# A change to a kernel

A Trainium2 kernel in raw Bass. Each change is traced through the code before it is run; then its result is given, and at the end why.

## The inputs

From the reference program:

~~~python
D_MODEL = 1024
BATCH = 1
SEQ = 512
DEPTH = 2
CTX_LEN = 256
GRID_W = 64
N_MOD = 9
D_FF = 2816
POOL_WINDOWS = (2, 4, 8, 16)
POOL_GROUP = 64
POOL_WIDTH = POOL_GROUP * len(POOL_WINDOWS)
MLA_HEADS = 4
MLA_NOPE = 64
MLA_ROPE = 32
MLA_V = 64
MLA_Q_RANK = 384
MLA_KV_RANK = 256
MLA_WIDTH = MLA_HEADS * MLA_V
DIFF_HEADS = 4
DIFF_DIM = 64
DIFF_V = 2 * DIFF_DIM
DIFF_WIDTH = DIFF_HEADS * DIFF_V
MIX_WIDTH = POOL_WIDTH + MLA_WIDTH + DIFF_WIDTH
IN_POOL = POOL_WIDTH
IN_MLA = MLA_Q_RANK + MLA_KV_RANK + MLA_ROPE
IN_DIFF = 3 * DIFF_HEADS * 2 * DIFF_DIM
IN_WIDTH = IN_POOL + IN_MLA + IN_DIFF
ROPE_BASE = 10000.0
Q_BLOCK = 128
EPS = 1e-6
kernel_name = "hymba_pool_mla_diff_macaron"
F32 = jnp.float32
_drawn_inputs = setup_inputs
def setup_inputs(seed: int = 0) -> dict:
    key = jax.random.key(seed)
    ks = iter(jax.random.split(key, 32))
    def nrm(shape, scale):
        return jax.random.normal(next(ks), shape, F32) * scale
    def gain(shape):
        return 1.0 + nrm(shape, 0.02)
    L = DEPTH
    return {
        "x": nrm((BATCH, SEQ, D_MODEL), 1.0),
        "c": nrm((BATCH, D_MODEL), 1.0),
        "ctx": nrm((BATCH, CTX_LEN, D_MODEL), 1.0),
        "c_ctx": nrm((D_MODEL,), 1.0),
        "w_mod": nrm((L, D_MODEL, N_MOD * D_MODEL), 0.5 * D_MODEL ** -0.5),
        "b_mod": nrm((L, N_MOD * D_MODEL), 0.01),
        "ffn1_norm": gain((L, D_MODEL)),
        "ffn1_w1": nrm((L, D_MODEL, D_FF), D_MODEL ** -0.5),
        "ffn1_w3": nrm((L, D_MODEL, D_FF), D_MODEL ** -0.5),
        "ffn1_w2": nrm((L, D_FF, D_MODEL), D_FF ** -0.5),
        "mix_norm": gain((L, D_MODEL)),
        "w_in": nrm((L, D_MODEL, IN_WIDTH), D_MODEL ** -0.5),
        "w_out": nrm((L, MIX_WIDTH, D_MODEL), MIX_WIDTH ** -0.5),
        "pool_w": nrm((L, len(POOL_WINDOWS), POOL_GROUP, POOL_GROUP), POOL_GROUP ** -0.5),
        "pool_scale": 1.0 + nrm((L, POOL_WIDTH), 0.1),
        "mla_q_norm": gain((L, MLA_Q_RANK)),
        "mla_w_uq": nrm((L, MLA_Q_RANK, MLA_HEADS * (MLA_NOPE + MLA_ROPE)), MLA_Q_RANK ** -0.5),
        "mla_kv_norm": gain((L, MLA_KV_RANK)),
        "mla_w_ukv": nrm((L, MLA_KV_RANK, MLA_HEADS * (MLA_NOPE + MLA_V)), MLA_KV_RANK ** -0.5),
        "diff_lambda": nrm((L, 4, DIFF_DIM), 0.1),
        "diff_subln": gain((L, DIFF_V)),
        "ffn2_norm": gain((L, D_MODEL)),
        "ffn2_w1": nrm((L, D_MODEL, D_FF), D_MODEL ** -0.5),
        "ffn2_w3": nrm((L, D_MODEL, D_FF), D_MODEL ** -0.5),
        "ffn2_w2": nrm((L, D_FF, D_MODEL), D_FF ** -0.5),
        "final_norm": gain((D_MODEL,)),
    }
def setup_inputs(seed=0):
    import zlib
    import numpy as np
    out = dict(_drawn_inputs(seed))
    spreads = {}
    factors = {'b_mod': 3.601,
     'ffn1_norm': 8.0,
     'mix_norm': 8.0,
     'pool_scale': 2.881,
     'mla_q_norm': 8.0,
     'mla_w_uq': 3.284,
     'mla_kv_norm': 8.0,
     'diff_lambda': 8.0,
     'diff_subln': 42.873,
     'ffn2_norm': 8.0,
     'final_norm': 7.956}
    for name, (base, spread) in spreads.items():
        noise = np.random.default_rng([zlib.crc32(name.encode()), seed]).standard_normal(out[name].shape)
        drawn = base * np.exp(spread * noise) if base else spread * noise
        out[name] = __import__('jax').numpy.asarray(drawn.astype(out[name].dtype))
    for name, factor in factors.items():
        out[name] = (out[name] * factor).astype(out[name].dtype)
    return out
~~~

## The kernel

This version passes the check below. Parts that the changes do not touch are left out, as marked.

~~~python
import math
from contextlib import ExitStack
import numpy as np
import concourse.bass as bass
from concourse import mybir
P = 128
D, SEQ, CTX, DEPTH = 1024, 512, 256, 2
TOK = SEQ + CTX
BLK = 512
TAIL = 320
SHIFT_AT = TOK
GRID_W = 64
# ... lines 13 to 15 left out
KD = D // P
# ... lines 17 to 23 left out
DDIM = 64
# ... lines 25 to 31 left out
UNITS_MOD = N_MOD * KD
PRO_UNITS = 2 * KD
MOD_T = 2
MOD_W = MOD_T * P
MOD_CUT = 6
LAG = 4
# ... lines 38 to 40 left out
SC_DIFF = DDIM ** -0.5
LAM_INIT = [0.8 - 0.6 * math.exp(-0.3 * i) for i in range(DEPTH)]
G_FFN1, G_MIX, G_FFN2, G_POOL, G_QN, G_KVN, G_SUB, G_LAYER = 0, 8, 16, 24, 26, 29, 31, 32
G_FINAL = DEPTH * G_LAYER
G_ROWS = G_FINAL + KD
# ... lines 46 to 49 left out
AX = mybir.AxisListType
def plan_sweeps():
    sweeps, base = [], 0
    def add(layer, what, n, kt, ctx, arg=0):
        nonlocal base
        sweeps.append(dict(layer=layer, what=what, n=n, kt=kt, ctx=ctx, arg=arg, base=base))
        base += n
    for i in range(DEPTH):
        more = i < DEPTH - 1
        for ffn in ("ffn1", "ffn2"):
            both = (ffn == "ffn1" or more,) * 2
            for g in range(GROUPS):
                add(i, ffn + "_up", FG, KD, both, g)
                add(i, ffn + "_down", KD // 2, FG, both, g)
            if ffn == "ffn1":
                add(i, "in", 2, KD, (more, more), 0)
                add(i, "in", 1, KD, (more, True), 4)
                add(i, "in", 1, KD, (True, True), 6)
                add(i, "in", 2, KD, (more, more), 8)
                add(i, "in", 4, KD, (True, True), 12)
                add(i, "out", KD // 2, KD, (more, more))
    for w in sweeps:
        w["to"] = next((v for v in sweeps if v["base"] > w["base"] and starts_norm(v)), None) if ends_step(w) else None
    return sweeps
def mod_tile(w):
    if w["layer"] == 0 and w["what"].startswith("ffn"):
        return PRO_UNITS + MOD_T * sum(v["n"] for v in plan_sweeps() if v["base"] < w["base"] and v["layer"] == 0
                                       and v["what"].startswith("ffn"))
    if w["layer"] == 1 and w["what"] == "ffn1_down" and w["arg"] == 0:
        return DEPTH * UNITS_MOD - MOD_T * w["n"]
    return None
# ... lines 81 to 100 left out
    return sum(1 for task in TASKS[:count] if task[2] == who)
# ... lines 102 to 106 left out
N_IN = sum(w["n"] for w in plan_sweeps() if w["layer"] == 0 and w["what"] == "in")
def units_before(w, what):
# ... lines 109 to 115 stand in the diff
N_COUNTS = ROWS + GRID_W + CTX
def build(nc, t, out):
    SWEEPS = plan_sweeps()
    with ExitStack() as stack:
        def sb(name, cols, dt=F32, parts=P):
            return stack.enter_context(nc.sbuf_tensor(name, [parts, cols], dt))
        def sem(name):
            return stack.enter_context(nc.semaphore(name))
        def overlay(*specs):
            with ExitStack() as s:
                return [s.enter_context(nc.sbuf_tensor(n, [P, c], dt)) for n, c, dt in specs]
# ... lines 127 to 130 left out
        ident = sb("ident", P)
        ones = sb("ones", P)
        fold = sb("fold", 32)
        mod = sb("mod", DEPTH * UNITS_MOD * 2)
        b_mod = sb("b_mod", DEPTH * UNITS_MOD)
        gains = sb("gains", G_ROWS)
        silu_c = sb("silu_c", KD * 2)
        scale_a = sb("scale_a", KD * 2)
        bias = [sb(f"bias{i}", 2) for i in range(2)]
        gate = sb("gate", KD * 2)
        neg_lam = sb("neg_lam", DEPTH)
        lam_sum = sb("lam_sum", 2 * DEPTH)
        lam_exp = sb("lam_exp", 2 * DEPTH)
        sub_gain = sb("sub_gain", DEPTH)
# ... lines 145 to 152 left out
        act_buf, hid_buf, sq = buf[0], buf[1], buf[2:4]
# ... lines 154 to 158 left out
        mod_w, mod_acc, *mod_part = overlay(("mod_w", KD * MOD_W, F32), ("mod_acc", 2 * MOD_W, F32),
                                            ("mod_part0", FG * 8 * MOD_T, F32), ("mod_part1", FG * 8 * MOD_T, F32))
# ... lines 161 to 167 stand in the diff
            ("pool_rows_lo", 2 * TOK, F32), ("cos_d", SEQ, F32), ("sin_d", SEQ, F32), ("perm_d", P, F32),
            ("perm_m", P, F32))
# ... lines 170 to 179 stand in the diff
        pair = [stack.enter_context(nc.psum_tensor(f"pair{i}", [P, 1024], F32)) for i in range(4)]
        raw_full = [sem(f"raw_full{s}") for s in range(2)]
# ... lines 182 to 184 left out
        pair_free = [sem(f"pair_free{s}") for s in range(2)]
        krope_full = sem("krope_full")
        c_full = sem("c_full")
# ... lines 188 to 199 stand in the diff
        xt_out = [sem("xt_out_act"), sem("xt_out_dve")]
        lam_ready = sem("lam_ready")
        fold_full = sem("fold_full")
# ... lines 203 to 205 left out
        mod_done = sem("mod_done")
        mod_out = sem("mod_out")
# ... lines 208 to 215 left out
        shift_ready = sem("shift_ready")
        nhi_ready = sem("nhi_ready")
        n_ready = sem("n_ready")
# ... lines 219 to 280 left out
        def norm_width(w):
            return TOK if w["what"] == "in" else width(w, 1)
        def is_krope(w, s):
            return w["what"] == "in" and w["arg"] == 6 and s == 1
        def width(w, s):
            return TOK if w["ctx"][s] else SEQ
        def tile(tensor, k, n=TOK, at=0):
            return tensor[:, bass.ds(k * TOK + at, n)]
# ... lines 289 to 299 stand in the diff
            L = w["layer"]
            chunk, gain = {"ffn1_up": (0, G_FFN1), "in": (3, G_MIX), "ffn2_up": (6, G_FFN2)}[w["what"]]
            return mod_col(L, chunk), L * G_LAYER + gain
# ... lines 303 to 324 left out
        def _(sp):
# ... lines 326 to 332 left out
            for a in range(TOK // P):
                src = t["x"][0][a * P:(a + 1) * P, :] if a < SEQ // P else t["ctx"][0][a * P - SEQ:(a + 1) * P - SEQ, :]
                sp.dma_start(x_tok[:, a * D:(a + 1) * D], src).then_inc(x_full, 16)
            for L in range(DEPTH):
                small(rows[0:UNITS_MOD, L * P:(L + 1) * P], as_rows(t["b_mod"][L]))
                for name, col in (("ffn1_norm", G_FFN1), ("mix_norm", G_MIX), ("ffn2_norm", G_FFN2),
# ... lines 339 to 341 left out
                    r0 = L * G_LAYER + col
                    small(rows[r0:r0 + v.shape[0], 2 * P:3 * P], v)
            small(rows[G_FINAL:G_ROWS, 2 * P:3 * P], as_rows(t["final_norm"]))
# ... lines 345 to 354 stand in the diff
                dst = raw_w[s][:, 0:w["kt"] * P].rearrange("p (k c) -> p k c", c=P)
# ... lines 356 to 360 left out
                else:
                    sp.dma_start(dst, cols(w, i, s)).then_inc(raw_full[s], 16)
            def load_mod(w, i, before, L):
                if w["layer"] == 0 and w["what"] == "ffn2_up" and w["arg"] == 0 and isinstance(i, int):
                    sp.wait_ge(pv_diff, N_STEPS[0])
                if not (isinstance(before, int) and before == 0):
                    sp.wait_ge(mod_sum, 2 * KD * before)
                src = t["w_mod"][L].rearrange("(k p) c -> p k c", p=P)
                sp.dma_start(mod_w[:, :].rearrange("p (k c) -> p k c", k=KD),
                             src[:, :, bass.ds((mod_tile(w) - L * UNITS_MOD + MOD_T * i) * P, MOD_W)]).then_inc(mod_full, 16)
            batches = 0
            for q, w in enumerate(SWEEPS):
                u0 = mod_tile(w)
# ... lines 374 to 379 stand in the diff
                for a, b in ((1, cut), (cut, w["n"])):
                    if a < b:
                        with sp.Fori(a, b) as i:
# ... lines 383 to 388 left out
                if w["what"] == "in" and w["arg"] == 0:
                    sp.dma_start(pool_inv, t["k_pool_inv"]).then_inc(counts_full, 16)
# ... lines 391 to 423 left out
        def _(pe):
            pe.wait_ge(c_full, 16 * 3)
            pe.transpose(pair[2][:, 0:2 * KD], c_rows[0:2 * KD, :], ident[0:2 * KD, 0:2 * KD]).then_inc(c_done, 1)
            for k in range(KD):
                if k == 0:
                    pe.wait_ge(x_full, 16 * (TOK // P))
                if k >= 2:
                    pe.wait_ge(xt_out[k % 2], k // 2)
# ... lines 432 to 437 left out
            for L in range(DEPTH):
                pe.transpose(pair[3][:, L * P:L * P + UNITS_MOD], rows[0:UNITS_MOD, L * P:(L + 1) * P],
                             ident[0:UNITS_MOD, 0:UNITS_MOD])
            pe.transpose(pair[3][:, 2 * P:2 * P + G_ROWS], rows[0:G_ROWS, 2 * P:3 * P], ident[0:G_ROWS, 0:G_ROWS])
# ... lines 442 to 460 stand in the diff
                    pe.wait_ge(std_ready, cnt["std"])
                pe.wait_ge(xsum_ready, KD * cnt["x"])
                for a, m in halves(w_cols):
                    pe.matmul(pair[3][:, a:a + m], ones[:, :], x_sum[:, a:a + m], start=True, stop=False)
                pe.wait_ge(xsq_ready, KD * cnt["x"])
                for a, m in halves(w_cols):
                    mm = pe.matmul(pair[3][:, a:a + m], ones[:, :], sq[1][:, a:a + m], start=False, stop=True)
                mm.then_inc(xsum_done, 1)
                cnt["std"] += 1
# ... lines 470 to 477 left out
            def values_mla(L, c):
# ... lines 479 to 487 left out
                for a in range(nk // P):
                    kt = k0 // P + a
# ... lines 490 to 504 left out
            def turn_diff(L, h, n):
# ... lines 506 to 508 left out
                elif h == 1:
                    pe.wait_ge(mla_out, sum(N_PIECES[:L + 1]))
                else:
                    pe.wait_ge(pt_mla, sum(N_STEPS[:L + 1]))
# ... lines 513 to 519 stand in the diff
                for wt, src in ((hi, src_hi), (hi, src_lo), (lo, src_hi)):
                    opens, closes = k == 0 and wt is hi and src is src_hi, k == w["kt"] - 1 and wt is lo
                    if down or w["what"] == "out":
                        for a, m in halves(width(w, s)):
# ... lines 524 to 533 stand in the diff
                if not (first and w["base"] == 0):
                    pe.wait_ge(pair_free[s], w["base"] + i)
            def norm_row(k):
                if k == 0:
                    pe.wait_ge(shift_ready, cnt["n"] // KD + 1)
                pe.wait_ge(n_ready, cnt["n"] + k + 1)
            def unit(w, i, s, first):
                open_slot(w, i, s, first)
                for k in range(w["kt"]):
                    if first and s == 0:
                        if w["what"].endswith("_down"):
                            pe.wait_ge(h_ready, cnt["h"] + k + 1)
# ... lines 546 to 551 stand in the diff
                    if n < KD:
                        norm_row(n)
                        row(w, n, 0)
                    if n == LAG:
                        if sums:
                            sum_stream(sums)
                        open_slot(w, 0, 1, True)
                    if n >= LAG:
                        row(w, n - LAG, 1)
# ... lines 561 to 592 left out
            def mod_fold(w):
                pe.wait_ge(fold_full, 16 * 4)
                pe.wait_ge(mod_folded, cnt["batch"])
                pe.wait_ge(mod_out, cnt["mod"])
                n = w["n"]
                for j in range(4):
                    mm = pe.matmul(pair[2][32 * j:32 * (j + 1), 0:2 * MOD_T * n], fold[:, :],
                                   mod_part[cnt["mod"] % 2][:, j:8 * MOD_T * n:4], start=True, stop=True)
                mm.then_inc(mod_done, 1)
                cnt["mod"] += 1
# ... lines 603 to 610 stand in the diff
                        sum_stream(norm_width(w))
                    if before is not None and mod_tile(before) is not None:
# ... lines 613 to 622 left out
            def mixer(L):
# ... lines 624 to 637 left out
                for a, (what, arg, _) in enumerate(TASKS):
# ... lines 639 to 653 left out
                    dst = task_start(a)
# ... lines 655 to 730 left out
                def values_diff(c):
# ... lines 732 to 739 left out
                    for a in range(nk // P):
                        kt = k0 // P + a
# ... lines 742 to 760 left out
            for q, w in enumerate(SWEEPS):
                if starts_norm(w):
# ... lines 763 to 773 stand in the diff
                if w["what"] == "in" and w["arg"] == 12 or w["what"].endswith("_up") and w["arg"] == 1:
                    cnt["n"] += KD
# ... lines 776 to 778 left out
            pe.wait_ge(n_ready, cnt["n"] + KD)
            for a in range(SEQ // P):
                if a < 2:
                    pe.wait_ge(pair_free[a], SWEEPS[-1]["base"] + SWEEPS[-1]["n"])
# ... lines 783 to 786 left out
                mm.then_inc(fin_done, 1)
        @block.scalar
# ... lines 789 to 800 stand in the diff
                if is_krope(w, s):
                    act.wait_ge(krope_full, 16 * (HEADS - 1) * (w["layer"] + 1))
                if not (first and w["base"] == 0):
                    act.wait_ge(unit_done[s], w["base"] + i)
                act.copy(hi_w[s][:, 0:w["kt"] * P], raw_w[s][:, 0:w["kt"] * P]).then_inc(hi_ready[s], 1)
# ... lines 806 to 815 left out
            def latent_rstd(L):
# ... lines 817 to 823 left out
                act.activation(rs_q[:, 0:m], rs_q[:, 0:m], ACT.Exp, scale=-0.5).then_inc(lat_rstd, 1)
            def square_x(i, s, w_cols):
                act.wait_ge(xsum_ready, KD * cnt["x"] + 2 * i + s)
                act.activation(sq[s][:, 0:w_cols], tile(x, 2 * i + s, w_cols), ACT.Square).then_inc(xsq_ready, 1)
            def std(src, w_cols, n):
# ... lines 829 to 831 left out
                act.wait_ge(log_ready, cnt["std"])
                act.activation(rstd[:, 0:w_cols], rstd[:, 0:w_cols], ACT.Exp, scale=-0.5).then_inc(std_ready, 1)
# ... lines 834 to 840 stand in the diff
                for e, a, m, of in blocks(w_cols):
                    ins = act.activation(n_hi[:, bass.ds(of(k), m)], tile(x, k, m, a), ACT.Identity,
                                         scale=scale_a[:, bass.ds(2 * k + e, 1)])
                ins.then_inc(nhi_ready, 1)
            def norm_x(w_cols, w):
                if w is not None:
                    if late_rows(w) and w["base"]:
                        before = [v for v in SWEEPS if v["layer"] == w["layer"] and v["what"] == "out"][0]
                        for s in range(2):
                            act.wait_ge(unit_done[s], before["base"] + before["n"])
# ... lines 851 to 854 left out
                        finish(before, before["n"] - 1, 1)
                        act.wait_ge(pair_free[0], before["base"] + before["n"])
# ... lines 857 to 874 stand in the diff
                if what.endswith("_up"):
                    if s == 0:
                        act.wait_ge(pair_free[0], n)
                        for e, (a, m) in parts:
                            ins = act.activation(act_buf[:, a:a + m], act_buf[:, a:a + m], ACT.Silu,
                                                 bias=bias[0][:, e:e + 1])
                        ins.then_inc(silu_done, 1)
                    else:
                        act.wait_ge(hid_ready, cnt["h"] + i + 1)
                        act.copy(tile(h_hi, i, width(w, 1)), hid_buf[:, 0:width(w, 1)]).then_inc(hhi_ready, 1)
# ... lines 885 to 932 left out
            def mixer(L):
# ... lines 934 to 938 left out
                for a, (what, arg, who) in enumerate(TASKS):
# ... lines 940 to 956 left out
                    else:
                        of, m = (mla_k, TOK) if what == "kn" else (mla_q, nq_all)
# ... lines 959 to 1017 left out
                act.activation(sub_sum[:, 0:n_steps], sub_sum[:, 0:n_steps], ACT.Exp, scale=-0.5).then_inc(sub_ready, 1)
                out_mla(n_steps - 1)
                high_mla(n_steps - 1)
                for h in range(HEADS):
# ... lines 1022 to 1034 stand in the diff
                    mixer(w["layer"])
                sweep(q)
# ... lines 1037 to 1039 left out
            for a in range(0, SEQ // P):
                act.wait_ge(fin_done, a + 1)
                act.copy(x_tok[:, a * D:(a + 1) * D], pair[a % 2][:, :]).then_inc(fin_out, 1)
        @block.vector
        def _(dve):
            links = 0
            def link(ins):
                nonlocal links
                links += 1
                ins.then_inc(dve_chain, 1)
# ... lines 1050 to 1055 stand in the diff
                dve.tensor_copy(tile(x, k), pair[1][:, 0:TOK]).then_inc(xt_out[1], 1)
            dve.wait_ge(cols_done, 1)
# ... lines 1058 to 1076 stand in the diff
                m = w["kt"] * P
                dve.tensor_tensor(lo_w[s][:, 0:m], raw_w[s][:, 0:m], hi_w[s][:, 0:m].bitcast(F32), ALU.subtract)\
                   .then_inc(lo_ready[s], 1)
            def clear_x():
                dve.memset(x_sum[:, :], 0.0).then_inc(xsum_ready, 1)
            def add_x(i, s, w_cols):
                dve.wait_ge(xsq_ready, KD * cnt["x"] + 2 * i + s + 1)
                dve.wait_ge(xsum_ready, KD * cnt["x"] + 2 * i + s + 1)
                dve.tensor_tensor(x_sum[:, 0:w_cols], x_sum[:, 0:w_cols], sq[s][:, 0:w_cols], ALU.add)\
                   .then_inc(xsum_ready, 1)
            def wait_rstd():
                dve.wait_ge(std_ready, cnt["std"] + 1)
                cnt["std"] += 1
            def scales(w):
                shift, gain = norm_of(w)
                dve.wait_ge(mod_out, cnt["mod"])
                for e in range(2):
                    ins = dve.scalar_tensor_tensor(out=scale_a[:, e:16:2], in0=mod[:, shift + 16 + e:shift + 32:2], scalar=1.0,
                                                   in1=gains[:, gain:gain + KD], op0=ALU.add, op1=ALU.mult)
                ins.then_inc(scale_ready, 1)
                cnt["scale"] += 1
# ... lines 1098 to 1105 stand in the diff
                    ins = dve.scalar_tensor_tensor(out=n_lo[:, bass.ds(of(k), m)], in0=tile(x, k, m, a),
                                                   scalar=scale_a[:, bass.ds(2 * k + e, 1)],
                                                   in1=n_hi[:, bass.ds(of(k), m)].bitcast(F32),
                                                   op0=ALU.mult, op1=ALU.subtract)
# ... lines 1110 to 1126 stand in the diff
                    low(0, w_cols)
                    low(1, w_cols)
                split_lo(w, 0, 1)
                if late_rows(w):
# ... lines 1131 to 1133 left out
                    if mod_tile(w) is not None:
                        mod_add(w, 0, 0, KD)
# ... lines 1136 to 1142 stand in the diff
                    if s == 1 and not (isinstance(i, int) and cnt["h"] + i == 0):
# ... lines 1144 to 1150 stand in the diff
                        for e, (a, m) in enumerate(halves(m_all)):
                            ins = dve.scalar_tensor_tensor(out=hid_buf[:, a:a + m], in0=hid_buf[:, a:a + m],
# ... lines 1153 to 1155 left out
                elif what == "in":
                    before = units_before(w, "in") + i
                    dve.wait_ge(unit_done[s], n)
                    if not (isinstance(before, int) and before == 0):
# ... lines 1160 to 1169 stand in the diff
                    for e, (a, m) in enumerate(halves(m_all)):
                        xs = tile(x, 2 * i + s, m, a)
                        ins = dve.scalar_tensor_tensor(out=xs, in0=pair[s][:, a:a + m],
                                                       scalar=gate[:, bass.ds((2 * i + s) * 2 + e, 1)], in1=xs,
                                                       op0=ALU.mult, op1=ALU.add)
                    ins.then_inc(pair_free[s], 1)
# ... lines 1176 to 1185 left out
            def latent_apply(L):
                dve.wait_ge(lat_rstd, L + 1)
                for t0, nt, gain, m, r in ((T_KV, 2, G_KVN, TOK, rs_kv), (T_Q, 3, G_QN, TOK if L < DEPTH - 1 else SEQ, rs_q)):
                    for k in range(nt):
                        g = L * G_LAYER + gain + k
                        ins = dve.scalar_tensor_tensor(out=tile(proj, t0 + k, m), in0=tile(proj, t0 + k, m),
                                                       scalar=gains[:, g:g + 1], in1=r[:, 0:m], op0=ALU.mult, op1=ALU.mult)
                    ins.then_inc(applied, 1)
            def hid_low(w, i):
                m_all = width(w, 1)
# ... lines 1196 to 1198 left out
            def mod_add(w, i, k0, k1, ahead=0):
                b = cnt["batch"] + i
                if k0 == 0:
                    dve.wait_ge(mod_full, (b + 1) * 16)
                    if not (isinstance(b, int) and b == 0):
                        dve.wait_ge(mod_folded, b)
                for k in range(k0, k1):
                    for e in range(2):
                        acc, part = mod_acc[:, e * MOD_W:(e + 1) * MOD_W], mod_w[:, k * MOD_W:(k + 1) * MOD_W]
                        gain = silu_c[:, 2 * k + e:2 * k + e + 1]
                        if k == 0:
                            ins = dve.tensor_scalar(acc, part, gain, None, ALU.mult)
                        else:
                            dve.wait_ge(mod_sum, 2 * KD * b + 2 * k + e - 1)
                            ins = dve.scalar_tensor_tensor(out=acc, in0=part, scalar=gain, in1=acc,
                                                           op0=ALU.mult, op1=ALU.add)
                        ins.then_inc(mod_sum, 1)
                if k1 < KD:
                    return
                dve.wait_ge(mod_sum, 2 * KD * (b + 1))
                at = i * (8 * MOD_T)
                dve.tensor_reduce(mod_part[(cnt["mod"] + ahead) % 2][:, bass.ds(at, 8 * MOD_T)],
                                  mod_acc[:, :].rearrange("p (j f) -> p j f", f=32), AX.X, ALU.add,
                                  apply_transpose=True).then_inc(mod_folded, 1)
            def mod_evict(w):
# ... lines 1224 to 1228 left out
                bias = b_mod[:, u:u + MOD_T * n].rearrange("p (b m) -> p b m", m=MOD_T)
                for e in range(2):
                    ins = dve.tensor_tensor(cols_of[:, :, :, e], sums[:, :, e, :], bias, ALU.add)
# ... lines 1232 to 1293 left out
            def rotate(L, a, arg, nq_all):
# ... lines 1295 to 1300 left out
                ins = dve.tensor_tensor(src, buf[0][:, 0:SEQ], buf[1][:, 0:SEQ], ALU.add)
# ... lines 1302 to 1406 left out
        def _(pool):
            links = 0
            def link(ins):
                nonlocal links
                links += 1
                ins.then_inc(pool_chain, 1)
                pool.wait_ge(pool_chain, links)
            def window_sums(length, view, g):
                src, dst = pool_a, pool_b
                for level in range(1, 2 * g + 3):
                    parts = slice(64, P) if level == 2 * g + 2 else slice(0, P)
                    lo, hi = 1 << (level - 1), length - (0, 0, 1, 3, 8)[level]
# ... lines 1419 to 1421 left out
                    src, dst = dst, src
# ... lines 1423 to 1434 left out
            for L in range(DEPTH):
# ... lines 1436 to 1440 left out
                for g in range(2):
# ... lines 1442 to 1455 left out
                    ins = pool.tensor_tensor(tile(proj, g, SEQ), pool_c[:, :], tile(proj, g, SEQ), ALU.subtract)
                    if L < DEPTH - 1:
# ... lines 1458 to 1464 left out
                        ins = pool.tensor_tensor(tile(proj, g, CTX, SEQ), pool_c[:, 0:CTX], tile(proj, g, CTX, SEQ),
# ... lines 1466 to 1507 left out
~~~

## The check

Each version is built for the chip and then run in the instruction-level simulator with its race detector on. The run must end, and the outputs must be finite and agree with the reference within bounds. A version can fail by a data race, a semaphore race, a deadlock, NaN or inf, wrong values, a read of memory that it has not written, or a refusal by the build. The simulator fills memory that was never written with NaN and refuses most reads of bytes that still belong to an earlier tile. The race detector takes semaphore waits and drains, with what follows from them, as order. Queue order serves between TensorE's matmuls and transposes, except in the row-tile case below; on another engine it does not order a compute instruction's write after an earlier compute instruction's read, whatever the distance. It also counts as data races, when nothing orders them, two engines on one PSUM bank and 32-partition quadrant, reads included; two matmuls from different row tiles of one tiling mode into one bank and quadrant; and two Pool instructions in which different Q7 cores both read or both write the same 16 partitions, the cores being counted from each operand's start partition. A wait on an engine's compute instruction covers its earlier compute instructions. Most reads of SBUF or PSUM bytes last written under another tensor's name are refused, padding included.

## Change 1, to the kernel above

~~~diff
--- before.py
+++ after.py
@@ -109,7 +109,7 @@
     return sum(v["n"] for v in plan_sweeps() if v["base"] < w["base"] and v["what"].endswith(what))
 def mods_before(L):
     first = next(w["base"] for w in plan_sweeps() if w["layer"] == L and w["what"] == "in")
-    return 1 + sum(1 for v in plan_sweeps() if v["base"] < first and mod_tile(v) is not None)
+    return 2 + sum(1 for v in plan_sweeps() if v["base"] < first and mod_tile(v) is not None)
 def late_rows(w):
     return w["base"] == 0 or w["what"] == "ffn2_up"
 N_SMALL = 4 + 7 * DEPTH
@@ -161,7 +161,7 @@
         pool_a, pool_b = overlay(("pool_a", 2 * TOK, F32), ("pool_b", 2 * TOK, F32))
         v_tok = sb("v_tok", (TOK // P) * 512)
         sb("to_line", 160)
-        pro_w1, mod_rows = overlay(("pro_w1", KD * D, F32), ("mod_rows", 2 * D, F32))
+        pro_scale, = overlay(("pro_scale", KD * D, F32))
         (_, wq_n, wq_r, _, mla_x, wk_n, wk_v, cos_m, sin_m, _, cos_d, sin_d, perm_d, perm_m) = overlay(
             ("pool_rows_hi", 2 * TOK, F32), ("wq_n", 3 * 256, F32), ("wq_r", 3 * P, F32), ("rest_hi", 3 * P, F32),
             ("mla_x", 2 * TOK, F32), ("wk_n", 512, F32), ("wk_v", 512, F32), ("cos_m", SEQ, F32), ("sin_m", SEQ, F32),
@@ -170,10 +170,11 @@
         n_hi = sb("n_hi", N_COLS, F32R)
         n_lo = sb("n_lo", N_COLS, F32R)
         proj, v_mla = overlay(("proj", T_IN * TOK, F32), ("v_mla", (TOK // P) * 256, F32))
-        x_tok, pro_w2, c_rows, rows, lam_row = overlay(("x_tok", (TOK // P) * D, F32), ("pro_w2", KD * D, F32),
-                                               ("c_rows", P, F32),
-                                               ("rows", 3 * P, F32), ("lam_row", DEPTH * 4 * DDIM, F32))
-        lam_prod = sq[0]
+        x_tok, pro_shift, c_rows, rows, lam_row, silu_wide = overlay(
+            ("x_tok", (TOK // P) * D, F32), ("pro_shift", KD * D, F32), ("c_rows", P, F32), ("rows", 3 * P, F32),
+            ("lam_row", DEPTH * 4 * DDIM, F32), ("silu_wide", KD * 32, F32))
+        mod_rows = [x_tok[:, m * D:(m + 1) * D] for m in range(2)]
+        lam_prod = x_tok[:, 2 * D:2 * D + TOK]
         h_hi = sb("h_hi", FG * TOK, F32R)
         h_lo = sb("h_lo", FG * TOK, F32R)
         pt_d, pt_m, squares = (proj[:, (T_DV + i) * TOK:(T_DV + i + 1) * TOK] for i in range(3))
@@ -188,12 +189,15 @@
         c_done = sem("c_done")
         small_full = sem("small_full")
         x_full = sem("x_full")
-        pro_full = [sem("pro_full0"), sem("pro_full1")]
+        pro_full = [[sem(f"pro_full_shift{r}") for r in range(2)],
+                    [sem(f"pro_full_scale{r}") for r in range(2)]]
         cols_done = sem("cols_done")
         ones_ready = sem("ones_ready")
         cols_out = sem("cols_out")
+        lam_out = sem("lam_out")
+        wide_zero = sem("wide_zero")
         mrow_done = sem("mrow_done")
-        mrow_out = [sem("mrow_out_act"), sem("mrow_out_dve")]
+        mrow_out = [sem("mrow_out_shift"), sem("mrow_out_scale")]
         tables_full = sem("tables_full")
         silu_ready = sem("silu_ready")
         xt_done = sem("xt_done")
@@ -289,11 +293,12 @@
         def blocks(n):
             lat = [(0, 0, 256, lambda k: k * BLK + CTX), (0, 256, 256, lambda k: KD * BLK + k * TAIL)]
             return lat + [(1, SEQ, CTX, lambda k: k * BLK)] * (n == TOK)
-        def streams(w, s):
+        def streams(w, s, extra):
             lead = 0 if w["ctx"][s] else CTX
-            return ((lead, BLK - lead, lambda k: k * BLK + lead), (BLK, 258, lambda k: KD * BLK + k * TAIL))
-        def shift_cols(tensor):
-            return tensor[:, KD * BLK:KD * BLK + KD * TAIL].rearrange("p (k c) -> p k c", c=TAIL)[:, :, 256:258]
+            return ((lead, BLK - lead, lambda k: k * BLK + lead), (BLK, 256 + extra, lambda k: KD * BLK + k * TAIL))
+        def shift_cols(part):
+            return n_hi[:, KD * BLK:KD * BLK + KD * TAIL].rearrange("p (k c) -> p k c", c=TAIL)\
+                [:, :, 256 + 2 * part:258 + 2 * part]
         def out_of(p, n):
             return [(0, SEQ, p[:, CTX:CTX + SEQ])] + [(SEQ, CTX, p[:, 0:CTX])] * (n == TOK)
         def norm_of(w):
@@ -345,10 +350,12 @@
             small(lam_row[0:1, :], t["diff_lambda"].rearrange("l a d -> (l a d)").rearrange("(o n) -> o n", o=1))
             for g in range(4):
                 sp.dma_start(fold[32 * g:32 * (g + 1), :], t["k_ident"][0:32, 0:32]).then_inc(fold_full, 16)
-            wm = t["w_mod"][0].rearrange("(k p) c -> p k c", p=P)
-            for m, dst in enumerate((pro_w1, pro_w2)):
-                sp.dma_start(dst[:, :].rearrange("p (k c) -> p k c", k=KD), wm[:, :, m * D:(m + 1) * D])\
-                  .then_inc(pro_full[m], 16)
+            def load_first_mod(m, dst):
+                wm = t["w_mod"][0].rearrange("(k p) c -> p k c", p=P)
+                for k in range(0, KD, KD // 2):
+                    sp.dma_start(dst[:, k * D:(k + KD // 2) * D].rearrange("p (k c) -> p k c", c=D),
+                                 wm[:, k:k + KD // 2, m * D:(m + 1) * D]).then_inc(pro_full[m][k // (KD // 2)], 16)
+            load_first_mod(1, pro_scale)
             def load_unit(w, i, s, first):
                 if not (first and w["base"] == 0):
                     sp.wait_ge(lo_ready[s], w["base"] + i)
@@ -374,6 +381,8 @@
                 if w["what"] != "out":
                     load_unit(w, 0, 0, True)
                     load_unit(w, 0, 1, True)
+                if q == 0:
+                    load_first_mod(0, pro_shift)
                 if u0 is not None:
                     load_mod(w, 0, batches, 0 if u0 < UNITS_MOD else 1)
                 cut = (UNITS_MOD - u0) // MOD_T if u0 is not None and u0 < UNITS_MOD < u0 + MOD_T * w["n"] else w["n"]
@@ -442,19 +451,22 @@
             pe.matmul(pair[3][:, 512:1024], ones[0:1, :], lam_row[0:1, :], start=True, stop=True).then_inc(cols_done, 1)
             def first_mod(m, src):
                 pe.wait_ge(silu_ready, 2)
-                pe.wait_ge(pro_full[m], 16)
-                for a in range(0, D, 512):
-                    for k in range(KD):
-                        mm = pe.matmul(pair[m][0:2, a:a + 512], silu_c[:, 2 * k:2 * k + 2],
-                                       src[:, k * D + a:k * D + a + 512], start=(k == 0), stop=(k == KD - 1))
+                for r in range(2):
+                    pe.wait_ge(pro_full[m][r], 16)
+                    for a in range(0, D, 512):
+                        for j in range(4):
+                            k = 4 * r + j
+                            mm = pe.matmul(pair[2][32 * j:32 * (j + 1), a:a + 512], silu_wide[:, 32 * k:32 * (k + 1)],
+                                           src[:, k * D + a:k * D + a + 512], start=(r == 0), stop=(r == 1))
                 mm.then_inc(mrow_done, 1)
-            def mod_columns():
-                for m in range(2):
-                    pe.wait_ge(mrow_out[m], 1)
-                    for u in range(m * KD, (m + 1) * KD):
-                        mm = pe.transpose(pair[2][:, 2 * u:2 * u + 2], mod_rows[0:2, u * P:(u + 1) * P], ident[0:2, 0:2])
+            def mod_columns(m):
+                pe.wait_ge(fold_full, 16 * 4)
+                pe.wait_ge(mrow_out[m], 1)
+                for u in range(KD):
+                    mm = pe.matmul(pair[2][:, 2 * u:2 * u + 2], mod_rows[m][:, u * P:(u + 1) * P], fold[:, 0:2],
+                                   start=True, stop=True)
                 mm.then_inc(mod_done, 1)
-            cnt = dict(x=0, sq=0, std=0, batch=0, mod=1, n=0, h=0, s=[0, 0], step=0, oact=0, mix=0)
+            cnt = dict(x=0, sq=0, std=0, batch=0, mod=2, n=0, h=0, s=[0, 0], step=0, oact=0, mix=0)
             def sum_stream(w_cols):
                 cnt["x"] += 1
                 if cnt["std"]:
@@ -513,7 +525,7 @@
                 for a in range(0, n, P):
                     mm = pe.transpose(pair[3 - h % 2][:, a:a + P], o_diff_at(h, a), ident[:, :])
                 mm.then_inc(turned_diff, 1)
-            def row(w, k, s):
+            def row(w, k, s, part=None):
                 down = w["what"].endswith("_down")
                 src_hi, src_lo = (h_hi, h_lo) if down else (n_hi, n_lo)
                 hi, lo = hi_w[s], lo_w[s]
@@ -524,10 +536,12 @@
                             mm = pe.matmul(pair[s][:, a:a + m], wt[:, k * P:(k + 1) * P], tile(src, k, m, a),
                                            start=opens, stop=closes)
                     else:
-                        for a, m, of in streams(w, s):
+                        for n, (a, m, of) in enumerate(streams(w, s, 0 if src is src_lo else 2 if wt is lo else 4)):
+                            if part not in (None, n):
+                                continue
                             mm = pe.matmul(pair[s][:, a:a + m], wt[:, k * P:(k + 1) * P],
                                            src[:, of(k):of(k) + m], start=opens, stop=closes)
-                if k == w["kt"] - 1:
+                if k == w["kt"] - 1 and part != 0:
                     mm.then_inc(unit_done[s], 1)
             def open_slot(w, i, s, first):
                 pe.wait_ge(lo_ready[s], w["base"] + i + 1)
@@ -546,6 +560,26 @@
                         else:
                             norm_row(k)
                     row(w, k, s)
+            def opening_pair(w):
+                open_slot(w, 0, 0, True)
+                for n in range(KD + LAG):
+                    if n < KD:
+                        pe.wait_ge(n_ready, n + 1)
+                        row(w, n, 0, 0)
+                    if n == LAG:
+                        open_slot(w, 0, 1, True)
+                    if n == KD - 2:
+                        pe.wait_ge(mod_out, 1)
+                        first_mod(0, pro_shift)
+                    if n >= LAG:
+                        row(w, n - LAG, 1, 0)
+                mod_columns(0)
+                pe.wait_ge(cols_out, 1)
+                sum_stream(norm_width(w))
+                pe.wait_ge(shift_ready, 1)
+                for s in range(2):
+                    for k in range(KD):
+                        row(w, k, s, 1)
             def first_pair(w, sums):
                 open_slot(w, 0, 0, True)
                 for n in range(KD + LAG):
@@ -603,8 +637,10 @@
             def sweep(w, before):
                 if w["what"] == "out":
                     out_pair(w)
+                elif w["base"] == 0:
+                    opening_pair(w)
                 elif pairs_up(w):
-                    first_pair(w, norm_width(w) if w["base"] else 0)
+                    first_pair(w, norm_width(w))
                 else:
                     unit(w, 0, 0, True)
                     if starts_norm(w):
@@ -763,11 +799,8 @@
                     if q == 0:
                         for e in range(2):
                             pe.wait_ge(xt_out[e], KD // 2)
-                        pe.wait_ge(cols_out, 1)
-                        first_mod(0, pro_w1)
-                        sum_stream(norm_width(w))
-                        first_mod(1, pro_w2)
-                        mod_columns()
+                        first_mod(1, pro_scale)
+                        mod_columns(1)
                 if w["what"] == "out":
                     mixer(w["layer"])
                 sweep(w, SWEEPS[q - 1] if q else None)
@@ -789,12 +822,13 @@
         def _(act):
             act.wait_ge(c_done, 1)
             for e in range(2):
-                act.activation(silu_c[:, e:2 * KD:2], pair[2][:, e * KD:(e + 1) * KD], ACT.Silu).then_inc(silu_ready, 1)
+                act.activation(silu_c[:, e:2 * KD:2], pair[2][:, e * KD:(e + 1) * KD], ACT.Silu)
+                if e == 0:
+                    act.wait_ge(wide_zero, 1)
+                act.activation(silu_wide[:, e:32 * KD:32], pair[2][:, e * KD:(e + 1) * KD], ACT.Silu).then_inc(silu_ready, 1)
             for k in range(0, KD, 2):
                 act.wait_ge(xt_done, k + 1)
                 act.copy(tile(x, k), pair[0][:, 0:TOK]).then_inc(xt_out[0], 1)
-            act.wait_ge(lam_ready, 1)
-            act.activation(lam_exp[:, :], lam_sum[:, :], ACT.Exp).then_inc(lam_ready, 1)
             cnt = dict(x=0, sq=0, std=0, used=None, n=0, h=0, step=0, s=0, otmp=0, dhi=0)
             def split_hi(w, i, s, first):
                 act.wait_ge(raw_full[s], (w["base"] + i + 1) * 16)
@@ -834,7 +868,7 @@
             def shift_high(w):
                 act.wait_ge(scale_ready, cnt["n"] // KD + 1)
                 shift, _ = norm_of(w)
-                act.copy(shift_cols(n_hi), mod[:, shift:shift + 2 * KD].rearrange("p (k e) -> p k e", e=2))\
+                act.copy(shift_cols(0), mod[:, shift:shift + 2 * KD].rearrange("p (k e) -> p k e", e=2))\
                    .then_inc(shift_hi, 1)
             def high(k, w_cols):
                 act.wait_ge(scale_ready, cnt["n"] // KD + 1)
@@ -857,18 +891,27 @@
                         for k in range(2, KD):
                             high(k, w_cols)
                         cnt["n"] += KD
+                    elif w["base"] == 0:
+                        high(0, w_cols)
+                        high(1, w_cols)
+                        split_hi(w, 0, 1, True)
+                        for k in range(2, KD):
+                            high(k, w_cols)
+                            if k in (3, 4, 5):
+                                square_x((k + 2) // 2, k % 2, TOK)
+                        act.wait_ge(mrow_done, 2)
+                        act.copy(mod_rows[0], pair[2][:, :]).then_inc(mrow_out[0], 1)
+                        act.wait_ge(mod_out, 2)
+                        shift_high(w)
+                        cnt["n"] += KD
                     else:
                         split_hi(w, 0, 1, True)
                 cnt["x"] += 1
                 act.wait_ge(xsum_done, cnt["x"])
                 std(pair[3], w_cols, D)
                 if w is not None and w["base"] == 0:
-                    act.wait_ge(mrow_done, 1)
-                    act.copy(mod_rows[0:2, 0:D], pair[0][0:2, :]).then_inc(mrow_out[0], 1)
-                    shift_high(w)
-                    for k in range(KD):
-                        high(k, w_cols)
-                    cnt["n"] += KD
+                    act.wait_ge(lam_ready, 1)
+                    act.activation(lam_exp[:, :], lam_sum[:, :], ACT.Exp).then_inc(lam_ready, 1)
             def finish(w, i, s):
                 n, what = w["base"] + i + 1, w["what"]
                 parts = list(enumerate(halves(width(w, s))))
@@ -1022,13 +1065,13 @@
                     act.wait_ge(turned_diff, L * HEADS + h + 1)
                     act.activation(tile(n_hi, M_DIFF + h, nq_all), pair[3 - h % 2][:, 0:nq_all], ACT.Identity,
                                    scale=sub_gain[:, L:L + 1]).then_inc(mhi_ready, 1)
-            act.wait_ge(cols_out, 1)
             for q, w in enumerate(SWEEPS):
                 if starts_norm(w):
                     if q == 0:
-                        for k in range(KD):
+                        for k in range(5):
                             act.wait_ge(xt_out[k % 2], k // 2 + 1)
                             square_x(k // 2, k % 2, TOK)
+                        act.wait_ge(xt_out[1], KD // 2)
                         split_hi(w, 0, 0, True)
                     norm_x(norm_width(w), w)
                 if w["what"] == "out":
@@ -1050,6 +1093,7 @@
                 dve.wait_ge(dve_chain, links)
             dve.memset(eps_col[:, :], EPS)
             dve.memset(ones[:, :], 1.0).then_inc(ones_ready, 1)
+            dve.memset(silu_wide[:, :], 0.0).then_inc(wide_zero, 1)
             dve.memset(x_sum[:, :], 0.0).then_inc(xsum_ready, 1)
             for k in range(1, KD, 2):
                 dve.wait_ge(xt_done, k + 1)
@@ -1058,19 +1102,27 @@
             dve.tensor_copy(b_mod[:, 0:UNITS_MOD], pair[3][:, 0:UNITS_MOD])
             dve.tensor_copy(b_mod[:, UNITS_MOD:], pair[3][:, P:P + UNITS_MOD])
             dve.tensor_copy(gains[:, :], pair[3][:, 2 * P:2 * P + G_ROWS])
-            link(dve.tensor_copy(lam_prod[:, 0:512], pair[3][:, 512:1024]))
-            lv = lam_prod[:, 0:512].rearrange("p (l two d) -> p l two d", two=2, d=DDIM)
-            products = lam_prod[:, 512:768].rearrange("p (l d) -> p l d", d=DDIM)
-            dve.tensor_tensor(products, lv[:, :, 0, :], lv[:, :, 1, :], ALU.mult).then_inc(cols_out, 1)
-            dve.wait_ge(cols_out, 1)
-            dve.tensor_reduce(lam_sum[:, :], products, AX.X, ALU.add).then_inc(lam_ready, 1)
-            dve.wait_ge(lam_ready, 2)
-            for L in range(DEPTH):
-                link(dve.tensor_tensor(neg_lam[:, L:L + 1], lam_exp[:, 2 * L + 1:2 * L + 2], lam_exp[:, 2 * L:2 * L + 1],
-                                       ALU.subtract))
-                link(dve.tensor_scalar(neg_lam[:, L:L + 1], neg_lam[:, L:L + 1], -LAM_INIT[L], None, ALU.add))
-                g = L * G_LAYER + G_SUB
-                link(dve.tensor_scalar(sub_gain[:, L:L + 1], gains[:, g:g + 1], 1.0 - LAM_INIT[L], None, ALU.mult))
+            def lam_first():
+                link(dve.tensor_copy(lam_prod[:, 0:512], pair[3][:, 512:1024]))
+                lv = lam_prod[:, 0:512].rearrange("p (l two d) -> p l two d", two=2, d=DDIM)
+                products = lam_prod[:, 512:768].rearrange("p (l d) -> p l d", d=DDIM)
+                dve.tensor_tensor(products, lv[:, :, 0, :], lv[:, :, 1, :], ALU.mult).then_inc(cols_out, 1)
+                dve.wait_ge(cols_out, 1)
+                dve.tensor_reduce(lam_sum[:, :], products, AX.X, ALU.add).then_inc(lam_ready, 1)
+            def lam_last():
+                dve.wait_ge(lam_ready, 2)
+                for L in range(DEPTH):
+                    link(dve.tensor_tensor(neg_lam[:, L:L + 1], lam_exp[:, 2 * L + 1:2 * L + 2], lam_exp[:, 2 * L:2 * L + 1],
+                                           ALU.subtract))
+                    link(dve.tensor_scalar(neg_lam[:, L:L + 1], neg_lam[:, L:L + 1], -LAM_INIT[L], None, ALU.add))
+                    g = L * G_LAYER + G_SUB
+                    link(dve.tensor_scalar(sub_gain[:, L:L + 1], gains[:, g:g + 1], 1.0 - LAM_INIT[L], None, ALU.mult))
+            def first_columns(m):
+                dve.wait_ge(mod_done, 2 - m)
+                for e in range(2):
+                    ins = dve.tensor_tensor(mod[:, 2 * m * KD + e:2 * (m + 1) * KD:2], pair[2][:, e:2 * KD:2],
+                                            b_mod[:, m * KD:(m + 1) * KD], ALU.add)
+                ins.then_inc(mod_out, 1)
             cnt = dict(x=0, std=0, n=0, scale=0, h=0, batch=0, mod=1, s=0, sp=[0, 0], ex=[0, 0], mhi=0, mix=0, mla=0)
             def split_lo(w, i, s):
                 dve.wait_ge(hi_ready[s], w["base"] + i + 1)
@@ -1098,8 +1150,8 @@
             def shift_low(w):
                 shift, _ = norm_of(w)
                 dve.wait_ge(shift_hi, cnt["scale"])
-                dve.tensor_tensor(shift_cols(n_lo), mod[:, shift:shift + 2 * KD].rearrange("p (k e) -> p k e", e=2),
-                                  shift_cols(n_hi).bitcast(F32), ALU.subtract).then_inc(shift_ready, 1)
+                dve.tensor_tensor(shift_cols(1), mod[:, shift:shift + 2 * KD].rearrange("p (k e) -> p k e", e=2),
+                                  shift_cols(0).bitcast(F32), ALU.subtract).then_inc(shift_ready, 1)
             def low(k, w_cols):
                 dve.wait_ge(nhi_ready, cnt["n"] + k + 1)
                 for e, a, m, of in blocks(w_cols):
@@ -1110,17 +1162,29 @@
                 ins.then_inc(n_ready, 1)
             def norm_x(w, w_cols):
                 if w["base"] == 0:
-                    for k in range(KD - 1):
+                    for k in range(3):
                         add_x(k // 2, k % 2, TOK)
+                    dve.wait_ge(mrow_done, 1)
+                    dve.tensor_copy(mod_rows[1], pair[2][:, :]).then_inc(mrow_out[1], 1)
+                    first_columns(1)
+                    scales(w)
                     split_lo(w, 0, 0)
-                    dve.wait_ge(mrow_done, 2)
-                    dve.tensor_copy(mod_rows[0:2, D:2 * D], pair[1][0:2, :]).then_inc(mrow_out[1], 1)
-                    dve.wait_ge(mod_done, 1)
-                    for e in range(2):
-                        ins = dve.tensor_tensor(mod[:, e:2 * PRO_UNITS:2], pair[2][:, e:2 * PRO_UNITS:2],
-                                                b_mod[:, 0:PRO_UNITS], ALU.add)
-                    ins.then_inc(mod_out, 1)
-                    scales(w)
+                    for k in range(KD):
+                        low(k, w_cols)
+                        if k == 1:
+                            split_lo(w, 0, 1)
+                        if 1 <= k < KD - 3:
+                            add_x((k + 2) // 2, k % 2, TOK)
+                    cnt["x"] += 1
+                    lam_first()
+                    first_columns(0)
+                    cnt["mod"] += 1
+                    shift_low(w)
+                    cnt["n"] += KD
+                    mod_add(w, 0, 0, KD)
+                    wait_rstd()
+                    lam_last()
+                    return
                 cnt["x"] += 1
                 if late_rows(w):
                     shift_low(w)
@@ -1136,7 +1200,8 @@
                 wait_rstd()
             def finish(w, i, s):
                 n, what = w["base"] + i + 1, w["what"]
-                m_all, bias_cols = width(w, s), pair[s][:, SHIFT_AT:SHIFT_AT + 2]
+                m_all = width(w, s)
+                bias_cols = pair[s][:, SHIFT_AT:SHIFT_AT + 4].rearrange("p (h e) -> p e h", e=2)
                 if what.endswith("_up"):
                     dst = (act_buf, hid_buf)[s]
                     dve.wait_ge(unit_done[s], n)
@@ -1144,7 +1209,7 @@
                         dve.wait_ge(h_ready, cnt["h"] + i)
                     for a, m, src in out_of(pair[s], m_all):
                         dve.tensor_tensor(dst[:, a:a + m], src, rstd[:, a:a + m], ALU.mult)
-                    dve.tensor_copy(bias[s][:, :], bias_cols).then_inc(pair_free[s], 1)
+                    dve.tensor_reduce(bias[s][:, :], bias_cols, AX.X, ALU.add).then_inc(pair_free[s], 1)
                     if s == 1:
                         dve.wait_ge(pair_free[1], n)
                         dve.wait_ge(silu_done, cnt["h"] + i + 1)
@@ -1160,10 +1225,10 @@
                         dve.wait_ge(in_done[s], before)
                     for a, m, src in out_of(pair[s], m_all):
                         dve.tensor_tensor(tile(proj, w["arg"] + 2 * i + s, m, a), src, rstd[:, a:a + m], ALU.mult)
+                    ins = dve.tensor_reduce(bias[s][:, :], bias_cols, AX.X, ALU.add)
                     if w["arg"] == T_DQ:
-                        ins = dve.tensor_scalar(bias[s][:, :], bias_cols, SC_DIFF, None, ALU.mult)
-                    else:
-                        ins = dve.tensor_copy(bias[s][:, :], bias_cols)
+                        link(ins)
+                        ins = dve.tensor_scalar(bias[s][:, :], bias[s][:, :], SC_DIFF, None, ALU.mult)
                     ins.then_inc(pair_free[s], 1)
                 else:
                     dve.wait_ge(unit_done[s], n)
~~~

### Trace

Step 1. Hunks in order.
- `mods_before`: constant 1 becomes 2.
- SBUF: `pro_scale` alone in its overlay; `pro_shift` takes `pro_w2`'s place; `silu_wide` (256 columns) added; `mod_rows` and `lam_prod` become slices of `x_tok`.
- Semaphores: `pro_full` 2x2; `lam_out`, `wide_zero` new; `mrow_out` renamed.
- `streams` gets `extra`; `shift_cols(part)` now lies in `n_hi` only, columns 256:258 and 258:260.
- SP: shift weights load after the first units.
- PE: `first_mod` into four quadrants of `pair[2]`; `mod_columns(m)` by matmul with `fold`; `cnt["mod"]=2`; `row` gets `part`; `opening_pair` new.
- ACT: `silu_wide`, early `high`, later `lam_exp`; the wait on `cols_out` is gone.
- DVE: `lam_first`, `lam_last`, `first_columns`, new first `norm_x`; bias by `tensor_reduce`.

Step 2. Space and aliasing. `overlay` frees its specs on exit, so `n_hi` starts where `pro_scale` does, and `h_hi`, with `h_lo` after it, starts where `x_tok` does. The x_tok overlay is 6144+8192+128+384+512+256 = 15616 columns. The up/down widths give FG times GROUPS = 22; with two groups `h_hi` plus `h_lo` is 2·11·768 = 16896, so the overlay fits under them. `pro_scale` with 8192 lies under the 2·6656 of `n_hi` and `n_lo`. No growth.

Step 3. Is `pro_scale` overwritten while PE reads it? `high` waits for `scale_ready`; `scales` follows `first_columns(1)`, which waits for `mod_done` 1, and PE gives that after `first_mod(1)`. Closed for `n_lo` too, since `low` waits for `nhi_ready`.

Step 4. `silu_wide`: DVE memset increments `wide_zero`; ACT waits for it before writing columns `e:256:32`; `silu_ready` reaches 2 after both e. PE waits for 2 before it reads them and before it overwrites `pair[2]`, which ACT was reading. All bytes are written: zeros, and two columns of each 32.

Step 5. `first_mod`. For r=0, a=0, j=0..3: out partitions 32j:32j+32, k=j, start. For r=1: k=4+j, accumulate. By the Trainium skill's PSUM page, start clears bits per bank and quadrant; a=512 is the other bank, j another quadrant, so nothing is cleared between r=0 and r=1. All matmuls have K=128, hence one row tile. Rows 32j+e hold partial sums, the other rows zero. `fold[32g+i, c]` is the identity, so `mod_rows[m]` times `fold[:, 0:2]` sums over j for e=0,1. The values are right.

Step 6. `pair[2]` hand-offs. PE `mrow_done` 1; DVE copies and gives `mrow_out[1]`; PE columns, `mod_done` 1; DVE reads, `mod_out` 1; PE waits `mod_out` 1 at n=6 before `first_mod(0)`; `mrow_done` 2; ACT copies, `mrow_out[0]`; PE columns, `mod_done` 2; DVE `mod_out` 2. Later `mod_fold` waits `mod_out` 2. Never two engines unordered there.
The target `mod[:, 2*m*KD+e:2*(m+1)*KD:2]` is 16+e:32:2 for m=1, the columns `scales` reads.

Step 7. `mod_rows` in `x_tok`: x transposes read `x_tok` on PE before `first_mod`, and both copies wait for `mrow_done`. `lam_prod` at 2048:2816 is written by DVE after the same wait. Names agree at reads. ACT's `h_hi` writes follow `hid_ready`, which DVE gives after `lam_first` and after PE's `unit_done`, which comes after `mod_columns(0)`. The same covers `pro_shift` and `silu_wide` under `h_hi` and `h_lo`.

Step 8. Squares. DVE adds 0..2, then at k=1..4 chunks 3,4,5,6: seven adds plus the memset make 8, the `KD` that `sum_stream` awaits. ACT squares 0..4, then at k=3,4,5 chunks 5,6,7. Chunk 4 needs `xsum_ready` 4 (adds 0..2), before DVE blocks on `mrow_done`. Chunk 5 needs 5, add 3 at DVE k=1, which needs only square 3 and `low(1)`. Chunk 6 needs add 4 at k=2, after `high(2)`. Chunk 7 needs add 5 at k=3, after square 5. No cycle.

Step 9. Does the removed ACT wait on `cols_out` leave something open? It kept `sq[0]` from `lam_prod`, which has moved. `eps_col` is used in `std`, after `xsum_done`, after `cols_out` on PE. `pair[3]`: PE waits `cols_out` before `sum_stream`, and DVE's copy out is linked before that. `b_mod` and `gains` copies precede add 0 on DVE, and add 1 waits for add 0, which covers them before `first_columns`. `high(6)` reads ACT's own tile 6: ordered through PE's wait on `xt_out` and `scale_ready`.

Step 10. Whole-start deadlock. PE: open slot 0 (`split_lo(0,0)`), `n_ready` 1.., slot 1 at n=4 (DVE k=1), `mod_out` 1, `n_ready` 8, `mrow_out[0]` (ACT after its highs), `cols_out` (DVE after its loop), sums, `shift_ready`. DVE: `lam_first` free, `first_columns(0)` by `mod_done` 2, `shift_low` by `shift_hi`, which needs `mod_out` 2. ACT `std` needs `xsum_done`, then `lam_ready` 1, given already; DVE `wait_rstd`, then `lam_ready` 2. All proceed.

Step 11. Split rows. Part 0 writes columns up to 512, bank 0 of `pair[s]`; part 1 writes from 512, bank 1, with its own start at k=0. `unit_done` only when `part != 0`. Part 0 reads no shift columns; part 1 comes after `shift_ready`. `pair[0]`, `pair[1]` were emptied: PE waits `xt_out` 4 each.

Step 12. Bias. Extras: hi·n_hi 4, hi·n_lo 0, lo·n_hi 2. PSUM 768:772 is opened whole by hi·n_hi at k=0. Columns 768:770 get (hi+lo)·shift_hi, 770:772 hi·shift_lo; `"p (h e) -> p e h"` reduced over X gives the two sums, equal to the old three terms. 260 ≤ `TAIL` 320. The closing `stop=True` matmul names only 258 columns; the PSUM page says `last_mm` has no observable effect. `shift_low` writes `n_hi` after `shift_hi`, so it inherits ACT's order after PE's readers.

Step 13. `link(ins)` in `finish` could stand in a loop, where a fixed count would go wrong. The query sweep is the one at arg 8 (narrow in layer 1, n=2), so a loop from 1 to 2 has one trip and counts match. The DVE loop itself is left out. The reduce is awaited before the in-place scaling, and `pair_free` comes on the later instruction.

Step 14. Counters: DVE `cnt["mod"]` goes 1 to 2 after `first_columns(0)`, PE starts at 2, so `mod_part` parity agrees and `mods_before` adds 2. The first `mod_add` runs after the increment. `mod_evict`'s waits are left out.

Step 15. No fault was found in the printed lines. The riskiest new access is PE's `first_mod(0, pro_shift)` overwriting `pair[2]` amid the opening rows, closed by `pe.wait_ge(mod_out, 1)`. What remains is hidden callers and the loop around `link`. The forecast is a pass.

Verdict before the run: it passes the check (chance of passing: 84 in 100).

### Result

The version passed the check. It also gave the right result on a Trainium2 chip.

## Why change 1 passed

A near version failed with a semaphore race:

~~~text
SemaphoreRace: PE (I-1014) waits for semaphore $116 pro_full_scale >= 16, which can be met by SP (I-83) (incremented it to 16) and also by SP (I-84) (incremented it to 32): on hardware the wait may pass after either.
~~~

From that version to this one:

~~~diff
--- before.py
+++ after.py
@@ -190,5 +190,6 @@
         small_full = sem("small_full")
         x_full = sem("x_full")
-        pro_full = [sem("pro_full_shift"), sem("pro_full_scale")]
+        pro_full = [[sem(f"pro_full_shift{r}") for r in range(2)],
+                    [sem(f"pro_full_scale{r}") for r in range(2)]]
         cols_done = sem("cols_done")
         ones_ready = sem("ones_ready")
@@ -354,5 +355,5 @@
                 for k in range(0, KD, KD // 2):
                     sp.dma_start(dst[:, k * D:(k + KD // 2) * D].rearrange("p (k c) -> p k c", c=D),
-                                 wm[:, k:k + KD // 2, m * D:(m + 1) * D]).then_inc(pro_full[m], 16)
+                                 wm[:, k:k + KD // 2, m * D:(m + 1) * D]).then_inc(pro_full[m][k // (KD // 2)], 16)
             load_first_mod(1, pro_scale)
             def load_unit(w, i, s, first):
@@ -452,5 +453,5 @@
                 pe.wait_ge(silu_ready, 2)
                 for r in range(2):
-                    pe.wait_ge(pro_full[m], 16 * (r + 1))
+                    pe.wait_ge(pro_full[m][r], 16)
                     for a in range(0, D, 512):
                         for j in range(4):
@@ -897,4 +898,6 @@
                         for k in range(2, KD):
                             high(k, w_cols)
+                            if k in (3, 4, 5):
+                                square_x((k + 2) // 2, k % 2, TOK)
                         act.wait_ge(mrow_done, 2)
                         act.copy(mod_rows[0], pair[2][:, :]).then_inc(mrow_out[0], 1)
@@ -1066,7 +1069,8 @@
                 if starts_norm(w):
                     if q == 0:
-                        for k in range(KD):
+                        for k in range(5):
                             act.wait_ge(xt_out[k % 2], k // 2 + 1)
                             square_x(k // 2, k % 2, TOK)
+                        act.wait_ge(xt_out[1], KD // 2)
                         split_hi(w, 0, 0, True)
                     norm_x(norm_width(w), w)
~~~

The place where the near version was refused is the split load of the first modulation weights. `load_first_mod` issues two DMAs per m, one for each half of the k tiles, and PE starts on half r as soon as that half has landed. In this version each half has its own semaphore: `.then_inc(pro_full[m][k // (KD // 2)], 16)`, and PE waits with `pe.wait_ge(pro_full[m][r], 16)`. Only one DMA can bring each semaphore to 16.

The near version put both halves on `pro_full[m]` and waited for `16 * (r + 1)`. The message shows the consequence: PE's wait for `pro_full_scale >= 16` "can be met by SP (I-83)" and also by SP (I-84). The skill's DMA page gives the chip-side reason: a DMA's semaphore counts up to 16 engines that finish independently, and completion is not FIFO, so with two DMAs in flight on one semaphore the value 16 need not mean that the first half has landed. The page asks for one semaphore per in-flight slot.

The other lines that differ between the two versions move three squares into the `high` loop and add `act.wait_ge(xt_out[1], KD // 2)`; the message does not concern them. By the printed code they matter too: with all eight squares first, ACT's square 5 waits for add 3, which DVE issues only after `low(1)`, and that waits for ACT's `high(1)`, which stands after the squares. That is a cycle, which the message does not mention. Whether the near version gives wrong data on a chip: not run.

The trace in hindsight. The forecast was right, but no step tested what the message reports. Step 1 only lists "`pro_full` 2x2", and step 5, on `first_mod`, checks the matmuls and not the waits on the two halves. The pass settles that doubt, and step 13's and step 14's doubts over the left-out DVE loop and `mod_evict`, for the simulator.

Step 13 rested on the left-out loop, step 14 on left-out waits, and step 2 on a guess of two groups ("with two groups").

Step 8's recount holds: adds 0 to 2 and 3 to 6 are seven, plus the memset 8, which is `KD`; squares 0 to 4 and 5 to 7 are eight. Its sentence that add 3 "needs only square 3 and `low(1)`" is false: `split_lo(w, 0, 1)` stands before add 3 in DVE's turn k=1 and waits for ACT's `split_hi(w, 0, 1, True)`. ACT issues that before its loop over k from 2, so there is still no cycle. Step 9 names the wrong wait: in the old code ACT's earlier `act.wait_ge(lam_ready, 1)` kept `sq[0]` from the reduce that reads `products`, and the wait on `cols_out` did not cover that reduce. Its conclusion stands, since `lam_prod` has moved.

To carry over. When one load is split into several DMAs so that a consumer can start on the first part, check that each part has its own semaphore, or that each later part's increment is ordered after the wait on the part before it or after the increments which that wait counts; a threshold of 16 on a semaphore that two DMAs in flight share does not say which of them landed.
